# A change to a kernel

A Trainium2 kernel in raw Bass. Each change is traced through the code before it is run; then its result is given, and at the end why.

## The inputs

From the reference program:

~~~python
D_MODEL = 1024
BATCH = 1
SEQ = 256
DEPTH = 2
DEC_BATCH = 8
DEC_SEQ = 16
PAST_LEN = 256
CHUNK = 64
N_MEM = 256
EPS = 1e-6
NEG_INF = -1e30
A_HEAD_DIM = 64
D_A = D_MODEL // 4
A_HEADS = D_A // A_HEAD_DIM
A_LEFT_CHUNKS = 8
A_REACH = A_LEFT_CHUNKS * CHUNK
A_BAND = (A_LEFT_CHUNKS + 1) * CHUNK
REL_CLIP = 128
A_SCALE = A_HEAD_DIM ** -0.5
B_QK_DIM = 64
B_V_DIM = 128
D_B = D_MODEL // 2
B_HEADS = D_B // B_V_DIM
D_BQK = B_HEADS * B_QK_DIM
RET_GAMMA_EXP0 = 5.0
ROPE_BASE = 10000.0
C_CHANNELS = D_MODEL // 4
CONV_WIDTH = 31
D_MIX = D_A + D_B + C_CHANNELS
D_IN = 3 * D_A + 2 * D_BQK + 2 * D_B + 2 * C_CHANNELS
X_HEADS = 4
X_HEAD_DIM = D_MODEL // X_HEADS
D_FF = 11 * D_MODEL // 4
N_EXPERTS = 8
TOP_K = 2
D_FF_EXPERT = D_FF // 2
N_DENSE = (DEPTH + 1) // 2
N_MOE = DEPTH // 2
kernel_name = 'hybrid_streaming_encoder_step'
~~~

The reference program's inputs, by name, type and shape:

~~~text
x_prompt: float32 [1, 256, 1024]
x_sample: float32 [8, 16, 1024]
cache_attn_k: float32 [2, 8, 256, 4, 64]
cache_attn_v: float32 [2, 8, 256, 4, 64]
state_ret: float32 [2, 8, 4, 64, 128]
state_conv: float32 [2, 8, 30, 256]
cache_mem_k: float32 [2, 8, 256, 4, 256]
cache_mem_v: float32 [2, 8, 256, 4, 256]
mem_prompt: float32 [1, 256, 1024]
norm_mix_g: float32 [2, 1024]
w_in: float32 [2, 1024, 2816]
rel_bias: float32 [2, 4, 257]
ret_gn_g: float32 [2, 512]
conv_w: float32 [2, 31, 256]
conv_b: float32 [2, 256]
conv_ln_g: float32 [2, 256]
conv_ln_b: float32 [2, 256]
w_out: float32 [2, 1024, 1024]
norm_mem_g: float32 [2, 1024]
wx_q: float32 [2, 1024, 1024]
wx_k: float32 [2, 1024, 1024]
wx_v: float32 [2, 1024, 1024]
wx_o: float32 [2, 1024, 1024]
norm_ffn_g: float32 [2, 1024]
ffn_w_gate: float32 [1, 1024, 2816]
ffn_w_up: float32 [1, 1024, 2816]
ffn_w_down: float32 [1, 2816, 1024]
router_w: float32 [1, 1024, 8]
moe_w_gate: float32 [1, 8, 1024, 1408]
moe_w_up: float32 [1, 8, 1024, 1408]
moe_w_down: float32 [1, 8, 1408, 1024]
final_norm_g: float32 [1024]
~~~

## The kernel

This version passes the check below. Parts that the changes do not touch are left out, as marked.

~~~python
from contextlib import ExitStack
import numpy as np
import concourse.bass as bass
from concourse import mybir
F32 = mybir.dt.float32
ALU = mybir.AluOpType
ACT = mybir.ActivationFunctionType
AX = mybir.AxisListType
P = 128
DEPTH = 2
D = 1024
SEQ = 256
NS = 8
TS = 16
PAST = 256
NT = 3
TOK = NT * P
KC = D // P
# ... lines 19 to 24 left out
CC = 256
# ... lines 26 to 30 left out
FF = 1408
FFK = FF // P
NE = 8
# ... lines 34 to 39 stand in the diff
FF_CHUNKS = [(0, 512), (512, 512), (1024, 384)]
FF_GROUPS = [(0, 4), (4, 4), (8, 3)]
CONST = {}
# ... lines 43 to 49 stand in the diff
def constants():
    c = np.zeros((P, NCONST), np.float32)
    def put(name, a):
        o, w = CONST[name]
        c[:, o:o + w] = np.asarray(a, np.float64).reshape(P, w)
# ... lines 55 to 57 left out
    pos = np.stack([p, P + p, PAST + p % TS], 1).astype(np.float32)
# ... lines 59 to 65 left out
    ds = (p % TS)[None, :] - (p % TS)[:, None]
# ... lines 67 to 71 left out
    km = np.exp((TS - 1.0 - p % TS)[:, None] * lg[None, :])
    put("kmask", km[:, :, None] * ((p // TS)[:, None, None] == np.arange(NS)[None, None, :]))
    own = (2 * np.arange(4)[None, :] + p[:, None] // 64)
# ... lines 75 to 80 stand in the diff
    return bass.AP(tensor=ap.tensor, offset=ap.offset, ap=dims[:axis] + [[0, n]] + dims[axis:])
def steps(ap, dims):
    return bass.AP(tensor=ap.tensor, offset=ap.offset, ap=[list(ap.ap[0])] + dims)
def rows(tensor_ap, offset, dims):
    return bass.AP(tensor=tensor_ap.tensor, offset=offset, ap=dims)
T = (6, 7)
def psum_jobs():
    jobs = []
    small = [0]
    big = [0]
    def one(key, who):
        jobs.append((key, (T[small[0] % 2],), who))
        small[0] += 1
    def product(name, chunks, tiles, who):
        for c in range(chunks):
            for t in range(tiles):
                jobs.append((name + (c, t), (3 * (big[0] % 2) + t,), who))
            big[0] += 1
# ... lines 99 to 105 left out
    for l in range(DEPTH):
# ... lines 107 to 172 left out
        jobs.append((("xos", l), (0, 1), "a"))
        product(("o", l), 2, NT, "v")
# ... lines 175 to 192 stand in the diff
    out = []
    def product(name, key, l, cols, tiles):
        for c, (c0, w) in enumerate(cols):
            for half in range(2):
                out.append((name, "rows", (l, 4 * half, 4, c0, w), key + (c, 0 if half == 0 else tiles - 1)))
    full = [(0, 512), (512, 512)]
    for l in range(DEPTH):
# ... lines 200 to 208 left out
        for r in range(5):
            if r < 4:
                for n in (2 * r, 2 * r + 1):
                    out.append(("cache_mem_k", "mem", (l, n), ("kTs", l, n, 3)))
            if r >= 1:
# ... lines 214 to 227 stand in the diff
    INDEX = {key: i for i, (key, _, _) in enumerate(JOBS)}
    DRAIN, PREV, _last, _n = {}, {}, {}, {"a": 0, "v": 0}
    for key, banks, who in JOBS:
# ... lines 231 to 235 left out
    BANK = {key: banks for key, banks, _ in JOBS}
    SLABS = slabs()
    with ExitStack() as ctx:
        def sem(name):
            return ctx.enter_context(nc.semaphore(name))
        total = [0]
        def sb(name, width):
            total[0] += width
            return ctx.enter_context(nc.sbuf_tensor(name, [P, width], F32))
        bank = [ctx.enter_context(nc.psum_tensor(f"bank{i}", [P, 512], F32)) for i in range(8)]
# ... lines 246 to 249 left out
        ring = sb("ring", R * SLAB)
# ... lines 251 to 254 left out
        gT = sb("gT", 48)
# ... lines 256 to 261 left out
        bc_cb = sb("bc_cb", CC)
        comb = sb("comb", NT * NE)[:, :].rearrange("p (t e) -> p t e", t=NT)
# ... lines 264 to 269 stand in the diff
            def __init__(self):
                self.at = 0
            def take(self, w):
                self.at += w
                assert self.at <= arena_w, (self.at, arena_w)
                return arena[:, self.at - w:self.at]
        def cut(ap, **k):
            names = list(k)
            s = "p (" + " ".join(names) + " w) -> p " + " ".join(names) + " w"
            return ap.rearrange(s, **k)
# ... lines 280 to 284 left out
        at0 = m.at
# ... lines 286 to 292 left out
        m.at = at0
# ... lines 294 to 298 left out
        m.at = max(end_a, end_b)
        ktA = m.take(4 * 512).rearrange("p (n b k) -> p n b k", n=4, b=2)
        s0 = m.take(16 * BV).rearrange("p (j h v) -> p j h v", j=4, h=BH)
# ... lines 302 to 312 stand in the diff
        htok = cut(n_.take(NT * D), t=NT)
        qx = cut(n_.take(NT * D), t=NT)
# ... lines 315 to 323 left out
        gated = cut(f.take(NT * 512), t=NT)
        acts = cut(f.take(2 * NT * 512), s=2 * NT)
        actT = cut(f.take(FFK * TOK), k=FFK)
# ... lines 327 to 333 stand in the diff
        rstd8 = sb("rstd8", NT * 4)[:, :].rearrange("p (t j) -> p t j", t=NT)
        lnag = sb("lnag", 8)
# ... lines 336 to 339 left out
        def const(name):
            off, w = CONST[name]
            return cst[:, off:off + w]
        ident = const("ident")
# ... lines 344 to 348 left out
        kdec = const("kdec").rearrange("p (t h) -> p t h", t=2)
        kmask = const("kmask").rearrange("p (h n) -> p h n", h=BH)
# ... lines 351 to 356 stand in the diff
        s_const = sem("constants_in")
        s_x = sem("x_in")
# ... lines 359 to 401 left out
        s_xexp = sem("cross_exp_ready")
        s_xp = sem("cross_p_ready")
# ... lines 404 to 415 stand in the diff
            def did(self, instruction, signal=None):
                s = self.own if signal is None else signal
                instruction.then_inc(s, 1)
                self.count[id(s)] = self.count.get(id(s), 0) + 1
                self.last = (s, self.count[id(s)])
            def emptied(self, instruction, *key):
                assert DRAIN[key][0] == self.who, key
                self.did(instruction, emptied[self.who])
                assert self.count[id(emptied[self.who])] == DRAIN[key][1], key
            def settle(self):
                self.eng.wait_ge(*self.last)
        def ready_x(eng, n, t):
            l, k = divmod(n, 3)
# ... lines 429 to 443 stand in the diff
                if how == "rows":
                    l, k0, nk, c0, w = where
                    src = a[name][l].rearrange("(k p) n -> p k n", p=P)[:, k0:k0 + nk, c0:c0 + w]
                    dst = base[:, 0:nk * w].rearrange("p (k n) -> p k n", k=nk)
                elif how == "past":
# ... lines 449 to 475 stand in the diff
            def begin(*key):
                for prev in PREV[key]:
                    wait_emptied(pe, *prev)
                return bank[BANK[key][0]]
            def end(instruction, *key):
                assert JOBS[at[0]][0] == key, (JOBS[at[0]][0], key)
                at[0] += 1
                instruction.then_inc(filled, 1)
            def slab(name):
                s = at[1]
                at[1] += 1
                assert SLABS[s][0] == name, (SLABS[s], name)
                pe.wait_ge(slab_in[s % R], 16 * (s // R + 1))
                return ring[:, (s % R) * SLAB:(s % R + 1) * SLAB]
            def turn(out, src):
                return nc.tensor.transpose(out, src, ident[0:src.shape[0], 0:src.shape[0]])
            def product(key, name, left, groups, w, tiles, c, ready=None):
                for g, (k0, nk) in enumerate(groups):
                    wt = slab(name)[:, 0:nk * w].rearrange("p (k n) -> p k n", k=nk)
                    for t in range(tiles):
                        if g == 0:
                            begin(*key, c, t)
                        out = bank[BANK[key + (c, t)][0]]
                        for k in range(k0, k0 + nk):
                            if ready:
                                ready(k, t)
                            ins = nc.tensor.matmul(out[:, 0:w], left(k, t), wt[:, k - k0, :],
                                                   start=(g == 0 and k == k0),
                                                   stop=(g == len(groups) - 1 and k == k0 + nk - 1))
                        if g == len(groups) - 1:
                            end(ins, *key, c, t)
            halves = [(0, 4), (4, 4)]
            def hT_at(k, t):
# ... lines 509 to 511 left out
            def norm(n):
                for t in range(NT):
                    pe.wait_ge(s_h, NT * n + t + 1)
                    for half in range(2):
                        b = begin("hT", n, t, half)
                        for j in range(4):
                            k = 4 * half + j
# ... lines 519 to 524 stand in the diff
            end(turn(b[:, 0:48], grow[0:48, :]), "gains")
            pe.wait_ge(s_mem, 16)
            for j in range(4):
# ... lines 528 to 533 left out
            for l in range(DEPTH):
# ... lines 535 to 762 left out
                for r in range(5):
# ... lines 764 to 783 left out
                    if r >= 1:
# ... lines 785 to 793 left out
                        for n2 in range(2):
                            n = 2 * q + n2
                            mem = slab("cache_mem_v").rearrange("p (m d) -> p m d", m=2)
# ... lines 797 to 802 left out
                                                           start=(mt == 0), stop=(mt == 1))
                end(ins, "xos", l)
# ... lines 805 to 810 stand in the diff
                    b = begin("route", l)
                    for t in range(NT):
                        for k in range(KC):
# ... lines 814 to 837 stand in the diff
            st = Steps(act, "a")
            A = nc.scalar.activation
            def copy(out, in_, *key):
                wait_filled(act, *key)
                st.emptied(A(out, in_, ACT.Copy), *key)
            def squares(n):
# ... lines 844 to 849 stand in the diff
            copy(gT[:, 0:48], bank[BANK[("gains",)][0]][:, 0:48], "gains")
            for j in range(4):
# ... lines 852 to 854 left out
            for l in range(DEPTH):
# ... lines 856 to 946 left out
                A(proj[:, :, CA:CA + CC], proj[:, :, CA:CA + CC], ACT.Silu).then_inc(s_oc, 1)
# ... lines 948 to 952 left out
                for n2 in range(2):
                    dst = o["new_ret_sample"][l].rearrange("(j s) h k v -> s k j h v", s=2)[n2]
                    for j in range(4):
                        act.dma_start(dst[:, j], s0[64 * n2:64 * n2 + 64, j]).then_inc(s_st, 16)
# ... lines 957 to 1013 left out
                if l % 2:
                    act.wait_ge(s_rmax, 1)
                    for t in range(NT):
# ... lines 1017 to 1039 stand in the diff
                if t < 2:
                    act.dma_start(o["y_prompt"][0, t * P:(t + 1) * P, :], htok[:, t, :]).then_inc(s_yo, 16)
                else:
                    act.dma_start(o["y_sample"].rearrange("n t d -> (n t) d"), htok[:, t, :]).then_inc(s_yo, 16)
# ... lines 1044 to 1048 left out
        def route(dve, st):
            V = nc.vector
            def go(ins, signal=None):
                st.did(ins, signal)
                st.settle()
# ... lines 1054 to 1070 left out
            go(V.scalar_tensor_tensor(p2, h1, -2.0, p_, ALU.mult, ALU.add))
            go(V.tensor_reduce(m2, p2, AX.X, ALU.max))
            go(V.tensor_tensor(w_, p2, insert(m2, 2, NE), ALU.is_equal))
# ... lines 1074 to 1079 stand in the diff
            go(V.tensor_tensor(m2, m2, den, ALU.mult))
# ... lines 1081 to 1086 stand in the diff
            V = nc.vector
            def norm_rows(n):
                for t in range(NT):
# ... lines 1090 to 1092 left out
            def norm_T(n):
                norm_rows(n)
                l, k = divmod(n, 3)
                for t in range(NT):
                    for half in range(2):
                        wait_filled(dve, "hT", n, t, half)
                        if n == 0 and t == 0 and half == 0:
                            wait_emptied(dve, "gains")
                        g0 = 16 * k + 8 * l + 4 * half
# ... lines 1102 to 1105 left out
            def add_x(name, l, *pre):
                for c in range(2):
                    for t in range(NT):
                        key = (name, l) + pre + (c, t)
# ... lines 1110 to 1115 stand in the diff
            for l in range(DEPTH):
                norm_T(3 * l)
                st.did(V.memset(up[:, :, 0:30], 0.0))
# ... lines 1119 to 1240 left out
                for j in range(4):
                    wait_filled(dve, "xs", l, j)
# ... lines 1243 to 1247 left out
                for t in range(2):
                    wait_emptied(dve, "xs", l, 2 * t + 1)
# ... lines 1250 to 1271 left out
                    st.did(V.tensor_scalar(pxs[:, r % 2, :], pxs[:, r % 2, :], ss, None, ALU.mult), s_xp)
                add_x("o", l)
# ... lines 1274 to 1291 stand in the diff
            st.settle()
            for t in range(NT):
                st.did(V.tensor_tensor(htok[:, t, :], htok[:, t, :], fgain, ALU.mult), s_y)
        @block.gpsimd
        def _(pool):
# ... lines 1297 to 1316 left out
            def load(l):
                pool.dma_start(cwr[0:31, :], a["conv_w"][l]).then_inc(s_cw, 16)
                pool.dma_start(cwr[31:32, :], a["conv_b"][l:l + 1]).then_inc(s_cw, 16)
# ... lines 1320 to 1330 left out
                for dst, name, w in ((bc_gn, "ret_gn_g", BH * BV), (bc_cg, "conv_ln_g", CC), (bc_cb, "conv_ln_b", CC)):
                    pool.dma_start(dst[:, :], rows(a[name], l * w, [[0, P], [1, w]])).then_inc(s_bc, 16)
                for n2 in range(2):
                    src = a["state_ret"][l].rearrange("(j s) h k v -> s k j h v", s=2)[n2]
                    for j in range(4):
                        pool.dma_start(s0[64 * n2:64 * n2 + 64, j], src[:, j]).then_inc(s_s0, 16)
            for l in range(DEPTH):
# ... lines 1338 to 1345 left out
                pool.dma_start(o["new_conv_prompt"][l, 0], proj[98:128, 1, CA:CA + CC]).then_inc(s_outp, 16)
                pool.dma_start(o["new_conv_sample"][l, :, 0:14, :], a["state_conv"][l, :, 16:30, :]).then_inc(s_outp, 16)
                pool.dma_start(o["new_conv_sample"][l, :, 14:30, :], proj[:, 2, CA:CA + CC]).then_inc(s_outp, 16)
# ... lines 1349 to 1407 left out
            pool.dma_start(fgain, rows(a["final_norm_g"], 0, [[0, P], [1, D]])).then_inc(s_fg, 16)
# ... lines 1409 to 1438 left out
~~~

## The check

Each version is built for the chip and then run in the instruction-level simulator with its race detector on. The run must end, and the outputs must be finite and agree with the reference within bounds. A version can fail by a data race, a semaphore race, a deadlock, NaN or inf, wrong values, a read of memory that it has not written, or a refusal by the build. The simulator fills memory that was never written with NaN and refuses most reads of bytes that still belong to an earlier tile.

## Change 1, to the kernel above

~~~diff
--- before.py
+++ after.py
@@ -34,6 +34,7 @@
 RLEN = 400
 RPAD = 143
 R = 4
+RF = 6
 SLAB = 2048
 GAMMA = [1.0 - 2.0 ** (-(5.0 + h)) for h in range(BH)]
 IN_CHUNKS = [(2304, 512), (0, 512), (512, 512), (1024, 512), (1536, 512), (2048, 256)]
@@ -43,7 +44,8 @@
 _at = 0
 for _name, _width in (("ident", P), ("cos", NT * 2 * 32), ("sin", NT * 2 * 32), ("decay", BH * 256),
                       ("decay_s", BH * P), ("qdec", BH * TS), ("kdec", 2 * BH), ("kmask", BH * NS),
-                      ("smask", 4 * P), ("cmask", P), ("minus_half", 4)):
+                      ("smask", 4 * P), ("cmask", P), ("minus_half", 4),
+                      ("before", P), ("ones", P), ("slots", P)):
     CONST[_name] = (_at, _width)
     _at += _width
 NCONST = _at
@@ -75,6 +77,9 @@
     put("smask", np.where(own[:, :, None] == (p // TS)[None, None, :], 0.0, NEG))
     put("cmask", np.where((p[:, None] < CHUNK) & (p[None, :] >= CHUNK), NEG, 0.0))
     put("minus_half", np.full((P, 4), -0.5))
+    put("before", p[:, None] < p[None, :])
+    put("ones", np.ones((P, P)))
+    put("slots", np.broadcast_to(p[None, :], (P, P)))
     return c
 def insert(ap, axis, n):
     dims = [list(d) for d in ap.ap]
@@ -175,18 +180,7 @@
         norm(3 * l + 2)
         if l % 2:
             one(("route", l), "v")
-        for e in range(NE if l % 2 else 2):
-            for c in range(4):
-                if c < 3:
-                    for kind in ("gate", "up"):
-                        for t in range(NT):
-                            jobs.append(((kind, l, e, c, t), (3 * (kind == "up") + t,), "a" if kind == "gate" else "v"))
-                if c:
-                    for t in range(NT):
-                        one(("aT", l, e, c - 1, t), "a")
-            for c in range(2):
-                for t in range(NT):
-                    jobs.append((("down", l, e, c, t), (3 * c + t,), "v"))
+            one(("pos", l), "v")
         big[0] = 0
     return jobs
 def slabs():
@@ -214,14 +208,49 @@
                 for n in (2 * r - 2, 2 * r - 1):
                     out.append(("cache_mem_v", "mem", (l, n), ("xpTs", l, r) if r < 4 else ("xos", l)))
         product("wx_o", ("o", l), l, full, NT)
-        for e in range(NE if l % 2 else 2):
-            for c, (c0, w) in enumerate(FF_CHUNKS):
-                for kind in ("gate", "up"):
-                    for half in range(2):
-                        out.append((kind, "ff", (l, e, 4 * half, 4, c0, w), (kind, l, e, c, 0 if half == 0 else NT - 1)))
-            for c in range(2):
-                for g, (k0, nk) in enumerate(FF_GROUPS):
-                    out.append(("down", "ffd", (l, e, k0, nk, 512 * c), ("down", l, e, c, 0 if g < 2 else NT - 1)))
+    return out
+def dense_jobs():
+    jobs, small = [], 0
+    for c in range(4):
+        if c < 3:
+            for kind in ("gate", "up"):
+                jobs += [((kind, c, t), (3 * (kind == "up") + t,), "a" if kind == "gate" else "v") for t in range(NT)]
+        if c:
+            for t in range(NT):
+                jobs.append((("aT", c - 1, t), (T[small % 2],), "a"))
+                small += 1
+    jobs += [(("down", c, t), (3 * c + t,), "v") for c in range(2) for t in range(NT)]
+    return jobs
+def dense_slabs():
+    out = []
+    for c, (c0, w) in enumerate(FF_CHUNKS):
+        for kind in ("gate", "up"):
+            for half in range(2):
+                out.append((kind, 4 * half, 4, c0, w, (kind, c, 0 if half == 0 else NT - 1)))
+    for c in range(2):
+        for g, (k0, nk) in enumerate(FF_GROUPS):
+            out.append(("down", k0, nk, 512 * c, 512, ("down", c, 0 if g < 2 else NT - 1)))
+    return out
+def routed_jobs():
+    jobs = [(("gather", 0), (6,), "v"), (("gather", 1), (7,), "v"), (("ST",), (6,), "a")]
+    for c in range(3):
+        for kind in ("gate", "up"):
+            jobs += [((kind, c, "first"), (), None), ((kind, c), (2 * (kind == "up") + c % 2,), "a" if kind == "gate" else "v")]
+        if c:
+            jobs.append((("aT", c - 1), (T[c % 2],), "a"))
+    jobs += [(("down", 0, 0), (), None), (("down", 0, 1), (), None), (("aT", 2), (T[1],), "a"), (("down", 0), (4,), "a"),
+             (("down", 1, 0), (), None), (("down", 1, 1), (), None), (("down", 1), (5,), "a")]
+    jobs += [(("scatter", c, t), ((0, 1, 2, 3, 6, 7)[3 * c + t],), "v") for c in range(2) for t in range(NT)]
+    return jobs
+def routed_slabs():
+    out = []
+    for c, (c0, w) in enumerate(FF_CHUNKS):
+        for kind in ("gate", "up"):
+            out.append((kind, 0, 4, c0, w, (kind, c, "first")))
+            out.append((kind, 4, 4, c0, w, (kind, c)))
+    for c in range(2):
+        for g, (k0, nk) in enumerate(FF_GROUPS):
+            out.append(("down", k0, nk, 512 * c, 512, ("down", c, g) if g < 2 else ("down", c)))
     return out
 def hybrid_encoder(nc, a, o, scratch):
     JOBS = psum_jobs()
@@ -264,6 +293,13 @@
         rw = sb("rw", KC * NE)[:, :].rearrange("p (k e) -> p k e", k=KC)
         rt = sb("rt", 8 * NT * NE)
         small = sb("small", 128)
+        mask = sb("chosen", NT * NE)[:, :].rearrange("p (t e) -> p t e", t=NT)
+        posm = sb("slot_of", NT * NE)[:, :].rearrange("p (t e) -> p t e", t=NT)
+        over = sb("over", NE * NT)[:, :].rearrange("p (e t) -> p e t", e=NE)
+        table = sb("table", NE * 2 * NT)[:, :].rearrange("p (e j) -> p e j", e=NE)
+        cur = sb("current", 2 * NT)[:, :]
+        full = sb("full", 4)[:, :]
+        flag = ctx.enter_context(nc.sbuf_tensor("largest_group", [P, 2], mybir.dt.int32))
         arena_w = (nc.sbuf_bytes_remaining() if callable(nc.sbuf_bytes_remaining) else nc.sbuf_bytes_remaining) // 4 - 128
         arena = ctx.enter_context(nc.sbuf_tensor("arena", [P, arena_w], F32))
         class Plan:
@@ -302,11 +338,12 @@
         kd = cut(m.take(2 * 256), t=2)
         spr = ktA.rearrange("p n b k -> p (n b k)")[:, 0:BH * BV]
         cw = cut(m.take(2 * 32), b=2)
-        cwr = m.take(CC)
-        cbufr = cut(m.take(2 * CC), g=2)
         up = cut(m.take(2 * (SEQ + 30)), b=2)
         us = m.take(2 * NS * 46).rearrange("p (b n w) -> p b n w", b=2, n=NS)
-        conv = cut(m.take(2 * TOK), b=2)
+        conv_ = m.take(2 * TOK)
+        conv = cut(conv_, b=2)
+        cwr = conv_[:, 0:CC]
+        cbufr = cut(conv_[:, CC:3 * CC], g=2)
         sig = proj[:, :, CB:CB + CC]
         rtmp = m.take(2 * 256)
         n_ = Plan()
@@ -327,7 +364,18 @@
         memtok = cut(arena[:, at0:at0 + 2 * D], t=2)
         grow = arena[:, at0 + 2 * D:at0 + 2 * D + P]
         relx = arena[:, at0 + 2 * D + P:at0 + 2 * D + P + RLEN]
-        fgain = arena[:, at0:at0 + D]
+        slot4 = f.take((RF - R) * SLAB)
+        end_dense = f.at
+        f.at = NT * D
+        hTe = cut(f.take(KC * P), k=KC)
+        S = cut(f.take(NT * P), t=NT)
+        ST = cut(f.take(NT * P), t=NT)
+        gated_e = cut(f.take(2 * 512), s=2)
+        acts_e = cut(f.take(2 * 512), s=2)
+        actT_e = cut(f.take(FFK * P), k=FFK)
+        Y = f.take(D)
+        assert f.at <= end_dense - (RF - R) * SLAB
+        fgain = arena[:, end_dense:end_dense + D]
         gnt = rtmp
         bnst = sb("bnst", 24)
         bnag = sb("bnag", NT * 8)[:, :].rearrange("p (t j) -> p t j", t=NT)
@@ -351,6 +399,7 @@
         smask = const("smask").rearrange("p (r k) -> p r k", r=4)
         cmask = const("cmask")
         minus_half = const("minus_half")
+        before, ones, slots = const("before"), const("ones"), const("slots")
         filled = sem("psum_filled")
         emptied = {"a": sem("psum_emptied_by_scalar"), "v": sem("psum_emptied_by_vector")}
         slab_in = [sem(f"slab_in{i}") for i in range(R)]
@@ -404,12 +453,74 @@
         s_rmax = sem("router_max_ready")
         s_rexp = sem("router_exp_ready")
         s_comb = sem("combine_ready")
+        s_mask = sem("chosen_ready")
+        s_cur = sem("current_row_ready")
+        s_S = sem("slot_matrix_ready")
+        s_flag = sem("largest_group_ready")
+        s_over = sem("overflow_row_ready")
+        s_xlast = sem("last_x_ready")
         s_y = sem("y_ready")
         def wait_filled(eng, *key):
             eng.wait_ge(filled, INDEX[key] + 1)
         def wait_emptied(eng, *key):
             who, n = DRAIN[key]
             eng.wait_ge(emptied[who], n)
+        class Loop:
+            def __init__(self, name, jobs, slabs, n):
+                self.jobs, self.slabs, self.n = jobs, slabs, n
+                self.index = {key: i for i, (key, _, _) in enumerate(jobs)}
+                self.bank = {key: banks for key, banks, _ in jobs}
+                self.filled = sem(name + "_filled")
+                self.emptied = {"a": sem(name + "_emptied_by_scalar"), "v": sem(name + "_emptied_by_vector")}
+                self.slab_in = [sem(f"{name}_slab_in{i}") for i in range(RF)]
+                self.per, self.drain, last = {"a": 0, "v": 0}, {}, {}
+                for key, banks, who in jobs:
+                    if who:
+                        self.per[who] += 1
+                        self.drain[key] = (who, self.per[who])
+                    for b in banks:
+                        last[b] = key
+                self.prev = {}
+                for key, banks, _ in jobs:
+                    self.prev[key] = [(last[b], True) if b not in self.prev else (self.prev[b], False) for b in banks]
+                    for b in banks:
+                        self.prev[b] = key
+                assert len(slabs) % RF == 0
+            def prime(self, instruction, who=None):
+                if who:
+                    instruction.then_inc(self.emptied[who], self.per[who])
+                else:
+                    instruction.then_inc(self.filled, len(self.jobs))
+            def wait_filled(self, eng, i, *key, back=0):
+                per = len(self.jobs)
+                eng.wait_ge(self.filled, i * per + (per * (1 - back) + self.index[key] + 1))
+            def wait_emptied(self, eng, i, *key, back=0):
+                who, k = self.drain[key]
+                eng.wait_ge(self.emptied[who], i * self.per[who] + (self.per[who] * (1 - back) + k))
+            def begin(self, pe, i, *key):
+                for prev, back in self.prev[key]:
+                    self.wait_emptied(pe, i, *prev, back=int(back))
+                return bank[self.bank[key][0]]
+            def emptied_by(self, instruction, *key):
+                instruction.then_inc(self.emptied[self.drain[key][0]], 1)
+            def slot(self, s):
+                k = s % RF
+                return ring[:, k * SLAB:(k + 1) * SLAB] if k < R else slot4[:, (k - R) * SLAB:(k - R + 1) * SLAB]
+            def stream(self, sp, gate, up_, down):
+                with sp.Fori(0, self.n) as i:
+                    for s, (kind, k0, nk, c0, w, _) in enumerate(self.slabs):
+                        t_ = {"gate": gate, "up": up_, "down": down}[kind]
+                        src = t_[bass.ds(i, 1), :, k0:k0 + nk, c0:c0 + w].rearrange("e p k n -> p (e k) n")
+                        dst = self.slot(s)[:, 0:nk * w].rearrange("p (k n) -> p k n", k=nk)
+                        self.wait_filled(sp, i, *self.slabs[(s - RF) % len(self.slabs)][5], back=int(s < RF))
+                        sp.dma_start(dst, src).then_inc(self.slab_in[s % RF], 16)
+            def slab(self, pe, i, s):
+                kind, _, nk, _, w, _ = self.slabs[s]
+                pe.wait_ge(self.slab_in[s % RF], i * (16 * len(self.slabs) // RF) + 16 * (s // RF + 1))
+                return self.slot(s)[:, 0:nk * w].rearrange("p (k n) -> p k n", k=nk)
+        half_ffn = Loop("ffn", dense_jobs(), dense_slabs(), 2)
+        routed = Loop("routed", routed_jobs(), routed_slabs(), NE)
+        overflow = Loop("overflow", dense_jobs(), dense_slabs(), NE)
         class Steps:
             def __init__(self, eng, who):
                 self.eng, self.own, self.count, self.last, self.who = eng, s_own[who], {}, None, who
@@ -429,15 +540,29 @@
             if n == 0:
                 eng.wait_ge(s_x, 32)
             elif n == 3 * DEPTH:
-                wait_emptied(eng, "down", l - 1, NE - 1, 1, t)
+                eng.wait_ge(s_xlast, 1)
             elif k == 0:
-                wait_emptied(eng, "down", l - 1, 1, 1, t)
+                half_ffn.wait_emptied(eng, half_ffn.n - 1, "down", 1, t)
             else:
                 wait_emptied(eng, ("out", "o")[k - 1], l, 1, t)
         block = ctx.enter_context(nc.Block())
         @block.sync
         def _(sp):
+            at_layer = [s for s, sl in enumerate(SLABS) if sl[0] == "w_in" and sl[2][0] == 1][0]
+            def ffn(w):
+                sp_gate = a["ffn_w_gate"][w].rearrange("(k p) (h n) -> h p k n", p=P, h=2)
+                sp_up = a["ffn_w_up"][w].rearrange("(k p) (h n) -> h p k n", p=P, h=2)
+                sp_down = a["ffn_w_down"][w].rearrange("(h k p) n -> h p k n", p=P, h=2)
+                return sp_gate, sp_up, sp_down
+            def moe(w):
+                return [a["moe_w_" + k][w].rearrange("e (k p) n -> e p k n", p=P) for k in ("gate", "up", "down")]
             for s, (name, how, where, _) in enumerate(SLABS):
+                if s == at_layer:
+                    wait_filled(sp, "o", 0, 1, NT - 1)
+                    half_ffn.stream(sp, *ffn(0))
+                if at_layer <= s < at_layer + R:
+                    key = half_ffn.slabs[len(half_ffn.slabs) - RF + s % R][5]
+                    half_ffn.wait_filled(sp, half_ffn.n - 1, *key)
                 if s >= R:
                     wait_filled(sp, *SLABS[s - R][3])
                 base = ring[:, (s % R) * SLAB:(s % R + 1) * SLAB]
@@ -449,27 +574,20 @@
                     l, g = where
                     src = a[name][l, 4 * g:4 * g + 4].rearrange("n (k p) h d -> p (n k) (h d)", p=P)
                     dst = base.rearrange("p (j d) -> p j d", j=8)
-                elif how == "mem":
+                else:
                     l, n = where
                     src = a[name][l, n].rearrange("(m p) h d -> p m (h d)", p=P)
                     dst = base.rearrange("p (j d) -> p j d", j=2)
-                elif how == "ff":
-                    l, e, k0, nk, c0, w = where
-                    if l % 2:
-                        t_, q0_ = a["moe_w_" + name][l // 2, e], c0
-                    else:
-                        t_, q0_ = a["ffn_w_" + name][l // 2], e * FF + c0
-                    src = t_.rearrange("(k p) n -> p k n", p=P)[:, k0:k0 + nk, q0_:q0_ + w]
-                    dst = base[:, 0:nk * w].rearrange("p (k n) -> p k n", k=nk)
-                else:
-                    l, e, k0, nk, c0 = where
-                    if l % 2:
-                        t_, r0 = a["moe_w_down"][l // 2, e], k0
-                    else:
-                        t_, r0 = a["ffn_w_down"][l // 2], e * FFK + k0
-                    src = t_.rearrange("(k p) n -> p k n", p=P)[:, r0:r0 + nk, c0:c0 + 512]
-                    dst = base[:, 0:nk * 512].rearrange("p (k n) -> p k n", k=nk)
                 sp.dma_start(dst, src).then_inc(slab_in[s % R], 16)
+            wait_filled(sp, "o", 1, 1, NT - 1)
+            routed.stream(sp, *moe(0))
+            sp.wait_ge(s_flag, 1)
+            largest = sp.value_load(flag[0:1, 0:1], min_val=0, max_val=TOK)
+            with sp.If(largest > P):
+                routed.wait_filled(sp, NE - 1, "down", 1)
+                overflow.stream(sp, *moe(0))
+            with sp.Else():
+                sp.wait_ge(s_flag, 1)
         @block.tensor
         def _(pe):
             at = [0, 0]
@@ -519,6 +637,93 @@
                             ins = turn(b[:, j * P:(j + 1) * P], htok[:, t, k * P:(k + 1) * P])
                         end(ins, "hT", n, t, half)
                 wait_emptied(pe, "hT", n, NT - 1, 1)
+            def dense_steps(L):
+                with pe.Fori(0, L.n) as i:
+                    at_ = [0]
+                    def product(kind, c, left, groups, w):
+                        for g, (k0, nk) in enumerate(groups):
+                            wt = L.slab(pe, i, at_[0])
+                            at_[0] += 1
+                            for t in range(NT):
+                                if g == 0:
+                                    L.begin(pe, i, kind, c, t)
+                                out = bank[L.bank[(kind, c, t)][0]]
+                                for k in range(k0, k0 + nk):
+                                    ins = nc.tensor.matmul(out[:, 0:w], left(k, t), wt[:, k - k0, :],
+                                                           start=(g == 0 and k == k0),
+                                                           stop=(g == len(groups) - 1 and k == k0 + nk - 1))
+                                if g == len(groups) - 1:
+                                    ins.then_inc(L.filled, 1)
+                    for c in range(4):
+                        if c < 3:
+                            product("gate", c, hT_at, halves, FF_CHUNKS[c][1])
+                            product("up", c, hT_at, halves, FF_CHUNKS[c][1])
+                        if c:
+                            for t in range(NT):
+                                L.wait_emptied(pe, i, "up", c - 1, t)
+                                b = L.begin(pe, i, "aT", c - 1, t)
+                                for j in range(FF_GROUPS[c - 1][1]):
+                                    ins = turn(b[:, j * P:(j + 1) * P],
+                                               acts[:, NT * ((c - 1) % 2) + t, j * P:(j + 1) * P])
+                                ins.then_inc(L.filled, 1)
+                    L.wait_emptied(pe, i, "aT", 2, NT - 1)
+                    for c in range(2):
+                        product("down", c, lambda k, t: actT[:, k, t * P:(t + 1) * P], FF_GROUPS, 512)
+            def routed_steps():
+                L = routed
+                with pe.Fori(0, NE) as i:
+                    at_ = [0]
+                    def group(kind, c, left, g, groups, w):
+                        wt = L.slab(pe, i, at_[0])
+                        at_[0] += 1
+                        k0, nk = groups[g]
+                        if g == 0:
+                            L.begin(pe, i, kind, c)
+                        out = bank[L.bank[(kind, c)][0]]
+                        for k in range(k0, k0 + nk):
+                            ins = nc.tensor.matmul(out[:, 0:w], left[:, k, :], wt[:, k - k0, :],
+                                                   start=(k == 0), stop=(g == len(groups) - 1 and k == k0 + nk - 1))
+                        ins.then_inc(L.filled, 1)
+                    def turn_acts(c):
+                        L.wait_emptied(pe, i, "up", c)
+                        b = L.begin(pe, i, "aT", c)
+                        for j in range(FF_GROUPS[c][1]):
+                            ins = turn(b[:, j * P:(j + 1) * P], acts_e[:, c % 2, j * P:(j + 1) * P])
+                        ins.then_inc(L.filled, 1)
+                    pe.wait_ge(s_S, i + 1)
+                    for g in range(2):
+                        b = L.begin(pe, i, "gather", g)
+                        for j in range(4):
+                            k = 4 * g + j
+                            for t in range(NT):
+                                ins = nc.tensor.matmul(b[:, j * P:(j + 1) * P], htok[:, t, k * P:(k + 1) * P],
+                                                       S[:, t, :], start=(t == 0), stop=(t == NT - 1))
+                        ins.then_inc(L.filled, 1)
+                    b = L.begin(pe, i, "ST")
+                    for t in range(NT):
+                        ins = turn(b[:, t * P:(t + 1) * P], S[:, t, :])
+                    ins.then_inc(L.filled, 1)
+                    L.wait_emptied(pe, i, "gather", 1)
+                    for c in range(3):
+                        for kind in ("gate", "up"):
+                            for g in range(2):
+                                group(kind, c, hTe, g, halves, FF_CHUNKS[c][1])
+                        if c:
+                            turn_acts(c - 1)
+                    L.wait_emptied(pe, i, "aT", 1)
+                    group("down", 0, actT_e, 0, FF_GROUPS, 512)
+                    group("down", 0, actT_e, 1, FF_GROUPS, 512)
+                    turn_acts(2)
+                    L.wait_emptied(pe, i, "aT", 2)
+                    group("down", 0, actT_e, 2, FF_GROUPS, 512)
+                    for g in range(3):
+                        group("down", 1, actT_e, g, FF_GROUPS, 512)
+                    for c in range(2):
+                        L.wait_emptied(pe, i, "down", c)
+                        for t in range(NT):
+                            b = L.begin(pe, i, "scatter", c, t)
+                            nc.tensor.matmul(b[:, :], ST[:, t, :], Y[:, c * 512:(c + 1) * 512],
+                                             start=True, stop=True).then_inc(L.filled, 1)
             pe.wait_ge(s_const, 16)
             pe.wait_ge(s_gain, 48)
             b = begin("gains")
@@ -805,6 +1010,7 @@
                 wait_emptied(pe, "xos", l)
                 for c in range(2):
                     product(("o", l), "wx_o", oT_at, halves, 512, NT, c)
+                (routed if l % 2 else half_ffn).prime(turn(bank[7][:, 0:P], ident))
                 norm(3 * l + 2)
                 if l % 2:
                     pe.wait_ge(s_rw, 16)
@@ -814,24 +1020,29 @@
                             ins = nc.tensor.matmul(b[:, t * NE:(t + 1) * NE], hT_at(k, t), rw[:, k, :],
                                                    start=(k == 0), stop=(k == KC - 1))
                     end(ins, "route", l)
-                for e in range(NE if l % 2 else 2):
-                    for c in range(4):
-                        if c < 3:
-                            w = FF_CHUNKS[c][1]
-                            product(("gate", l, e), "gate", hT_at, halves, w, NT, c)
-                            product(("up", l, e), "up", hT_at, halves, w, NT, c)
-                        if c:
-                            for t in range(NT):
-                                wait_emptied(pe, "up", l, e, c - 1, t)
-                                b = begin("aT", l, e, c - 1, t)
-                                for j in range(FF_GROUPS[c - 1][1]):
-                                    ins = turn(b[:, j * P:(j + 1) * P],
-                                               acts[:, NT * ((c - 1) % 2) + t, j * P:(j + 1) * P])
-                                end(ins, "aT", l, e, c - 1, t)
-                    wait_emptied(pe, "aT", l, e, 2, NT - 1)
-                    for c in range(2):
-                        product(("down", l, e), "down", lambda k, t: actT[:, k, t * P:(t + 1) * P],
-                                FF_GROUPS, 512, NT, c)
+                    pe.wait_ge(s_mask, 1)
+                    b = begin("pos", l)
+                    for t in range(NT):
+                        for j in range(t + 1):
+                            nc.tensor.matmul(b[:, t * NE:(t + 1) * NE], before if j == t else ones, mask[:, j, :],
+                                             start=(j == 0), stop=(j == t))
+                    for t in range(NT):
+                        ins = nc.tensor.matmul(b[:, NT * NE:(NT + 1) * NE], ones, mask[:, t, :],
+                                               start=(t == 0), stop=(t == NT - 1))
+                    end(ins, "pos", l)
+                    routed_steps()
+                    pe.wait_ge(s_flag, 1)
+                    largest = pe.value_load(flag[0:1, 0:1], min_val=0, max_val=TOK)
+                    with pe.If(largest > P):
+                        routed.wait_emptied(pe, NE - 1, "scatter", 1, NT - 1)
+                        overflow.prime(turn(bank[7][:, 0:P], ident))
+                        dense_steps(overflow)
+                    with pe.Else():
+                        pe.wait_ge(s_flag, 1)
+                else:
+                    dense_steps(half_ffn)
+                    half_ffn.wait_emptied(pe, half_ffn.n - 1, "aT", 2, NT - 1)
+                    half_ffn.wait_emptied(pe, half_ffn.n - 1, "down", 1, NT - 1)
             assert at == [len(JOBS), len(SLABS)]
         @block.scalar
         def _(act):
@@ -844,6 +1055,42 @@
                 for t in range(NT):
                     ready_x(act, n, t)
                     st.did(A(htok[:, t, :], x[:, t, :], ACT.Square, accum_out=stat[:, t:t + 1]), s_sq)
+            def dense_steps(L):
+                with act.Fori(0, L.n) as i:
+                    for c in range(4):
+                        if c < 3:
+                            w = FF_CHUNKS[c][1]
+                            for t in range(NT):
+                                L.wait_emptied(act, i, "up", (c - 1) % 3, t, back=int(c == 0))
+                                L.wait_filled(act, i, "gate", c, t)
+                                L.emptied_by(A(gated[:, t, 0:w], bank[t][:, 0:w], ACT.Silu), "gate", c, t)
+                        if c:
+                            k0, nk = FF_GROUPS[c - 1]
+                            for t in range(NT):
+                                L.wait_filled(act, i, "aT", c - 1, t)
+                                L.emptied_by(A(actT[:, k0:k0 + nk, t * P:(t + 1) * P],
+                                               bank[L.bank[("aT", c - 1, t)][0]][:, 0:nk * P].rearrange(
+                                                   "p (k n) -> p k n", k=nk), ACT.Copy), "aT", c - 1, t)
+            def routed_steps():
+                L = routed
+                with act.Fori(0, NE) as i:
+                    def copy(out, w, *key):
+                        L.wait_filled(act, i, *key)
+                        L.emptied_by(A(out, bank[L.bank[key][0]][:, 0:w], ACT.Copy), *key)
+                    def turned(c):
+                        k0, nk = FF_GROUPS[c]
+                        copy(actT_e[:, k0:k0 + nk, :].rearrange("p k n -> p (k n)"), nk * P, "aT", c)
+                    copy(ST.rearrange("p t n -> p (t n)"), NT * P, "ST")
+                    for c in range(3):
+                        w = FF_CHUNKS[c][1]
+                        L.wait_emptied(act, i, "up", (0, 1, 0)[c], back=int(c < 2))
+                        L.wait_filled(act, i, "gate", c)
+                        L.emptied_by(A(gated_e[:, c % 2, 0:w], bank[L.bank[("gate", c)][0]][:, 0:w], ACT.Silu), "gate", c)
+                        if c:
+                            turned(c - 1)
+                    turned(2)
+                    for c in range(2):
+                        copy(Y[:, c * 512:(c + 1) * 512], 512, "down", c)
             act.dma_start(x[:, 0:2, :], a["x_prompt"].rearrange("b (t p) d -> p (b t) d", p=P)).then_inc(s_x, 16)
             act.dma_start(x[:, 2, :], a["x_sample"].rearrange("n t d -> (n t) d")).then_inc(s_x, 16)
             act.dma_start(memtok, a["mem_prompt"].rearrange("b (t p) d -> p (b t) d", p=P)).then_inc(s_mem, 16)
@@ -1017,23 +1264,19 @@
                         ins = A(rtv(1)[:, t, :], rtv(0)[:, t, :], ACT.Exp, bias=stat[:, 8 + t:9 + t],
                                 accum_out=stat[:, 12 + t:13 + t])
                         st.did(ins, s_rexp)
-                for e in range(NE if l % 2 else 2):
-                    for c in range(4):
-                        if c < 3:
-                            w = FF_CHUNKS[c][1]
-                            for t in range(NT):
-                                if (l, e, c) != (0, 0, 0):
-                                    pe_, pc = (e, c - 1) if c else ((e - 1, 2) if e else (1, 2))
-                                    pl = l if (c or e) else l - 1
-                                    wait_emptied(act, "up", pl, pe_, pc, t)
-                                wait_filled(act, "gate", l, e, c, t)
-                                st.emptied(A(gated[:, t, 0:w], bank[t][:, 0:w], ACT.Silu), "gate", l, e, c, t)
-                        if c:
-                            k0, nk = FF_GROUPS[c - 1]
-                            for t in range(NT):
-                                copy(actT[:, k0:k0 + nk, t * P:(t + 1) * P],
-                                     bank[BANK[("aT", l, e, c - 1, t)][0]][:, 0:nk * P].rearrange(
-                                         "p (k n) -> p k n", k=nk), "aT", l, e, c - 1, t)
+                if l % 2:
+                    routed.prime(A(full[:, 0:1], minus_half[:, 0:1], ACT.Copy), "a")
+                    routed_steps()
+                    act.wait_ge(s_flag, 1)
+                    largest = act.value_load(flag[0:1, 0:1], min_val=0, max_val=TOK)
+                    with act.If(largest > P):
+                        overflow.prime(A(full[:, 0:1], minus_half[:, 0:1], ACT.Copy), "a")
+                        dense_steps(overflow)
+                    with act.Else():
+                        act.wait_ge(s_flag, 1)
+                else:
+                    half_ffn.prime(A(full[:, 0:1], minus_half[:, 0:1], ACT.Copy), "a")
+                    dense_steps(half_ffn)
                 squares(3 * l + 3)
             for t in range(NT):
                 act.wait_ge(s_y, t + 1)
@@ -1074,6 +1317,7 @@
             go(V.tensor_tensor(w_, w_, order, ALU.mult))
             go(V.tensor_reduce(mw, w_, AX.X, ALU.max))
             go(V.tensor_tensor(h2, w_, insert(mw, 2, NE), ALU.is_equal))
+            go(V.tensor_tensor(mask, h1, h2, ALU.add), s_mask)
             go(V.tensor_tensor(den, m1, m2, ALU.add))
             go(V.reciprocal(den, den))
             go(V.tensor_tensor(m1, m1, den, ALU.mult))
@@ -1081,6 +1325,21 @@
             go(V.tensor_tensor(h1, h1, insert(m1, 2, NE), ALU.mult))
             go(V.tensor_tensor(h2, h2, insert(m2, 2, NE), ALU.mult))
             go(V.tensor_tensor(comb, h1, h2, ALU.add), s_comb)
+            wait_filled(dve, "pos", 1)
+            b = bank[BANK[("pos", 1)][0]]
+            go(V.tensor_reduce(full[:, 1:2], b[:, NT * NE:(NT + 1) * NE], AX.X, ALU.max))
+            st.emptied(V.scalar_tensor_tensor(posm, b[:, 0:NT * NE].rearrange("p (t e) -> p t e", t=NT), 1.0, mask,
+                                              ALU.add, ALU.mult), "pos", 1)
+            st.settle()
+            go(V.tensor_scalar(posm, posm, 1.0, None, ALU.subtract))
+            for t in range(NT):
+                st.did(V.tensor_scalar(S[:, t, :], slots, posm[:, t, 0:1], None, ALU.is_equal), s_S if t == 2 else None)
+            st.did(V.tensor_copy(flag[:, 0:1], full[:, 1:2]), s_flag)
+            go(V.memset(table, -1.0))
+            st.did(V.tensor_copy(table[:, :, 0:NT], comb.rearrange("p t e -> p e t")))
+            st.did(V.tensor_copy(table[:, 0:NE - 1, NT:2 * NT], posm[:, :, 1:NE].rearrange("p t e -> p e t")))
+            go(V.tensor_scalar(over, posm.rearrange("p t e -> p e t"), P - 0.5, None, ALU.is_ge))
+            go(V.tensor_tensor(over, over, comb.rearrange("p t e -> p e t"), ALU.mult))
         @block.vector
         def _(dve):
             st = Steps(dve, "v")
@@ -1110,6 +1369,55 @@
                         wait_filled(dve, *key)
                         xs = x[:, t, c * 512:(c + 1) * 512]
                         st.emptied(V.tensor_tensor(xs, bank[BANK[key][0]][:, :], xs, ALU.add), *key)
+            def dense_steps(L):
+                with dve.Fori(0, L.n) as i:
+                    if L is overflow:
+                        L.wait_emptied(dve, i, "up", 2, NT - 1, back=1)
+                        V.tensor_copy(cur[:, 0:NT], over[:, bass.ds(i, 1), :].rearrange("p e t -> p (e t)")).then_inc(s_over, 1)
+                        dve.wait_ge(s_over, i + 1)
+                    for c, (c0, w) in enumerate(FF_CHUNKS):
+                        for t in range(NT):
+                            if c >= 2:
+                                L.wait_filled(dve, i, "aT", c - 2, t)
+                            L.wait_filled(dve, i, "up", c, t)
+                            L.wait_emptied(dve, i, "gate", c, t)
+                            sc = cur[:, t:t + 1] if L is overflow else 1.0
+                            L.emptied_by(V.scalar_tensor_tensor(acts[:, NT * (c % 2) + t, 0:w], bank[3 + t][:, 0:w], sc,
+                                                                gated[:, t, 0:w], ALU.mult, ALU.mult), "up", c, t)
+                    for c in range(2):
+                        for t in range(NT):
+                            L.wait_filled(dve, i, "down", c, t)
+                            xs = x[:, t, c * 512:(c + 1) * 512]
+                            L.emptied_by(V.tensor_tensor(xs, bank[3 * c + t][:, :], xs, ALU.add), "down", c, t)
+            def routed_steps():
+                L = routed
+                with dve.Fori(0, NE) as i:
+                    L.wait_emptied(dve, i, "scatter", 1, NT - 1, back=1)
+                    V.tensor_copy(cur, table[:, bass.ds(i, 1), :].rearrange("p e j -> p (e j)")).then_inc(s_cur, 1)
+                    for g in range(2):
+                        L.wait_filled(dve, i, "gather", g)
+                        g0 = 16 * 2 + 8 + 4 * g
+                        L.emptied_by(V.tensor_tensor(
+                            hTe[:, 4 * g:4 * g + 4, :], bank[L.bank[("gather", g)][0]][:, :].rearrange(
+                                "p (k n) -> p k n", k=4), insert(gT[:, g0:g0 + 4], 2, P), ALU.mult), "gather", g)
+                    L.wait_filled(dve, i, "ST")
+                    dve.wait_ge(s_cur, i + 1)
+                    for t in range(NT):
+                        ins = V.tensor_scalar(S[:, t, :], slots, cur[:, NT + t:NT + t + 1], None, ALU.is_equal)
+                    ins.then_inc(s_S, 1)
+                    for c, (c0, w) in enumerate(FF_CHUNKS):
+                        L.wait_filled(dve, i, "up", c)
+                        L.wait_emptied(dve, i, "gate", c)
+                        if c == 2:
+                            L.wait_filled(dve, i, "aT", 0)
+                        L.emptied_by(V.tensor_tensor(acts_e[:, c % 2, 0:w], bank[L.bank[("up", c)][0]][:, 0:w],
+                                                     gated_e[:, c % 2, 0:w], ALU.mult), "up", c)
+                    for c in range(2):
+                        for t in range(NT):
+                            L.wait_filled(dve, i, "scatter", c, t)
+                            xs = x[:, t, c * 512:(c + 1) * 512]
+                            L.emptied_by(V.scalar_tensor_tensor(xs, bank[L.bank[("scatter", c, t)][0]][:, :],
+                                                                cur[:, t:t + 1], xs, ALU.mult, ALU.add), "scatter", c, t)
             dve.wait_ge(s_relr, 16)
             st.did(V.tensor_copy(relx[0:8, 0:RPAD], relx[0:8, RPAD:RPAD + 1].to_broadcast([8, RPAD])), s_relx)
             dve.wait_ge(s_const, 16)
@@ -1274,18 +1582,20 @@
                 norm_T(3 * l + 2)
                 if l % 2:
                     route(dve, st)
-                for e in range(NE if l % 2 else 2):
-                    for c, (c0, w) in enumerate(FF_CHUNKS):
-                        for t in range(NT):
-                            if c >= 2:
-                                wait_filled(dve, "aT", l, e, c - 2, t)
-                            wait_filled(dve, "up", l, e, c, t)
-                            wait_emptied(dve, "gate", l, e, c, t)
-                            sc = comb[:, t, e:e + 1] if l % 2 else 1.0
-                            st.emptied(V.scalar_tensor_tensor(acts[:, NT * (c % 2) + t, 0:w], bank[3 + t][:, 0:w], sc,
-                                                              gated[:, t, 0:w], ALU.mult, ALU.mult),
-                                       "up", l, e, c, t)
-                    add_x("down", l, e)
+                    routed.prime(V.memset(full[:, 2:3], 0.0), "v")
+                    routed_steps()
+                    dve.wait_ge(s_flag, 1)
+                    largest = dve.value_load(flag[0:1, 0:1], min_val=0, max_val=TOK)
+                    with dve.If(largest > P):
+                        overflow.prime(V.memset(full[:, 2:3], 0.0), "v")
+                        dense_steps(overflow)
+                        overflow.wait_emptied(dve, NE - 1, "down", 1, NT - 1)
+                    with dve.Else():
+                        routed.wait_emptied(dve, NE - 1, "scatter", 1, NT - 1)
+                    V.memset(full[:, 2:3], 0.0).then_inc(s_xlast, 1)
+                else:
+                    half_ffn.prime(V.memset(full[:, 2:3], 0.0), "v")
+                    dense_steps(half_ffn)
             n = 3 * DEPTH
             norm_rows(n)
             dve.wait_ge(s_fg, 16)
~~~

### Trace

1. Hunks in order.
 - Constants: `RF = 6`; three 128-wide constants `before`, `ones`, `slots`.
 - Job and slab lists: FFN entries leave `psum_jobs`/`slabs`; `("pos", l)` joins; dense and routed lists appear.
 - SBUF: small tiles `mask`, `posm`, `over`, `table`, `cur`, `full`, `flag`; `cwr` and `cbufr` move into `conv_`; arena gains `slot4`, `hTe`, `S`, `ST`, `gated_e`, `acts_e`, `actT_e`, `Y`; `fgain` moves.
 - `Loop`: nine semaphores each, three instances; `ready_x` retargeted.
 - Sync, PE, ACT and DVE: FFN becomes runtime loops; the routed layer gathers 128 slots per expert, and an `If` runs a dense overflow pass.

2. Space and layout. `f.at = NT*D` shows scratch following `htok` at 3072. Dense: gated ends at 4608, acts at 7680, actT at 11904, `slot4` at 16000. Routed: hTe ends at 4096, S 4480, ST 4864, gated_e 5888, acts_e 6912, actT_e 8320, Y 9344. The assert needs 9344 <= 11904, which holds. Tile growth is about 516 words; the m plan gives back 768. The arena's total cannot be formed.

3. Does priming give the right first-trip values? Dense has 33 jobs: 18 gate/up, 9 aT, 6 down. PE adds 33 to `filled`. A `back=1` wait at i=0 asks for index+1 <= 33, met by the prime; a `back=0` wait asks for 33+index+1, met only by the real job. At i=1 each grows by 33. Each counter is incremented by one engine, so no other increment can satisfy these waits.

4. Streamed slots. Dense and routed each hold 18 slabs over 6 slots, so 3 per slot and 48 counts a trip. `slab` waits for 16, 32, 48 on trip 0 and 64 on trip 1. Slab 0 of trip 1 waits for slab 12's reader through `back=1`, and slab 6 for slab 0's. A slot's next DMA follows the PE read of the former load, so its semaphore has one DMA in flight. After `half_ffn`, main slot `s % R` waits for the key of slab 12+slot, its last user.

5. Routed PE order against `routed_jobs`: gather 0, gather 1, ST, gate0 first/full, up0, gate1, up1, aT0, gate2, up2, aT1, down0 g0 and g1, aT2, down0, three for down1, six scatters. The code emits exactly this order. ACT drains ST, gate0, gate1, aT0, gate2, aT1, aT2, down0, down1: nine in list order. DVE drains two gathers, three ups, six scatters: eleven in list order.

6. Banks on a middle trip. Gate uses 0,1,0; up 2,3,2; down 4,5; scatters 0,1,2,3,6,7. Gather0 in bank 6 waits for the prior scatter (1,1), ST for gather0, aT1 for ST, scatter (1,1) for aT1. Bank 7 runs gather1, aT0, aT2, scatter (1,2). The open down0 accumulation sits in bank 4 while aT2 writes bank 7, so its written bits survive.

7. Do a loop's first bank uses ignore main-list drains? Prime satisfies `begin` at i=0, but PE first does `pe.wait_ge(s_S, i + 1)`; DVE raises `s_S` after draining `pos`. `norm` ended with a wait on the last hT drain. For the dense loop that same wait, cumulative on "v", covers the `o` sums. On leaving, PE waits for aT 2 and down 1.

8. `gated_e` looks short: for c=0 ACT waits for `up` 0 of the prior trip, while half 0 was last read by up2. Does ACT overwrite early? ACT first copies ST of trip i; PE's ST waits for gather0's DVE drain of trip i, which follows up2 of trip i-1 in DVE's FIFO. That chain orders it. For c=2 it waits for this trip's up0, correctly.

9. Other reuse. `acts_e` half 0 at c=2 waits for aT0 filled. Half 0 on the next trip follows DVE's wait on scatters, later than aT2. Y and ST rewrites wait for later PE jobs than the scatters that read them. S is rewritten after `wait_filled(..."ST")`, later than both gathers.

10. `cur`: DVE waits for its own last scatter drain, copies row i, then `dve.wait_ge(s_cur, i + 1)` precedes every use. Row i holds comb of expert i and positions of expert i+1. Route builds expert 0's S, giving `s_S`=1; trip 7 uses row 7's -1 positions and raises 9, harmlessly. `table` is memset and settled, then filled, and a later settle covers the fills.

11. Arithmetic. `before[k,m]` is k<m, and `ones` covers earlier tiles, so PSUM holds the count of earlier choosers. `(pos+1)*mask-1` gives -1 for non-choosers. Gather contracts tokens against S and DVE applies gain base 40+4g, matching `16 * k + 8 * l + 4 * half`. Scatter contracts slots and multiplies by comb. The overflow row is comb where position >= 127.5, hence exactly the tokens that S drops. Every scalar is a [P,1] fp32 operand; one PSUM input per DVE op.

12. Residual x. Scatter adds on the next trip follow the loop-head wait on the last scatter. Dense adds follow PE gate and up jobs that waited for the old down drains. The branch ends with drain waits, then `s_xlast`, which `ready_x` requires at n=6. All engines branch on the same `flag`, read after `s_flag`.

13. Overflow entry: PE waits for the last routed scatter before rewriting bank 7 by its prime; sync waits for `down` 1, after all weight reads. The layer prime also writes bank 7, right after the `o` product; the last bank-7 drain before it lies in left-out lines, though PE has waited for `xos` emptied.

14. Moved aliases. `cwr`/`cbufr` are loaded by pool into `conv_`, and `slot4` and `fgain` cover 11904–17024. The waits in `load`, the conv writers and the `s0` offset are in left-out lines. No printed line shows a collision, nor rules one out.

15. No printed line fails. The riskiest new access is ACT's write of `gated_e` half 0, closed by gather0's drain through ST. The residual risk is a race at the aliases of step 14. The forecast is a pass.

Verdict before the run: it passes the check (chance of passing: 72 in 100).

### Result

The version passed the check.

## Why change 1 passed

A near version failed with a data race:

~~~text
RaceCondition: Single-core race (core 0)
WRITE(current) without proper synchronization with prior op READ(current) which is DVE instruction #709, but this WRITE is only synchronized with DVE instructions through #705.
[cut]
~~~

From that version to this one:

~~~diff
--- before.py
+++ after.py
@@ -1373,4 +1373,5 @@
                 with dve.Fori(0, L.n) as i:
                     if L is overflow:
+                        L.wait_emptied(dve, i, "up", 2, NT - 1, back=1)
                         V.tensor_copy(cur[:, 0:NT], over[:, bass.ds(i, 1), :].rearrange("p e t -> p (e t)")).then_inc(s_over, 1)
                         dve.wait_ge(s_over, i + 1)
@@ -1392,4 +1393,5 @@
                 L = routed
                 with dve.Fori(0, NE) as i:
+                    L.wait_emptied(dve, i, "scatter", 1, NT - 1, back=1)
                     V.tensor_copy(cur, table[:, bass.ds(i, 1), :].rearrange("p e j -> p (e j)")).then_inc(s_cur, 1)
                     for g in range(2):
~~~

The new buffer `cur` (SBUF name "current") is rewritten at the head of each trip while earlier reads may be pending. In `routed_steps` the six scatter sums read `cur[:, t:t + 1]` as their scalar. The next trip starts with `V.tensor_copy(cur, table[...])`, again on DVE.

The near version lacked both head waits. There, DVE's last semaphore evidence about its own work came through PE: the scatters follow `turn_acts(2)`, which waits for `up` 2, so nothing confirmed the scatters' own reads. The message says this: WRITE(current) after READ by DVE #709, synchronized only through #705. The likely pair is the routed copy and a scatter of the trip before; the ids are not tied to lines.

`L.wait_emptied(dve, i, "scatter", 1, NT - 1, back=1)` closes it: 11 at trip 0, met by the prime, then 22 at trip 1, reached when trip 0's last scatter finishes.

In the overflow loop the down products already follow all `up` drains, so later trips are ordered. Its added wait matters at trip 0: it asks for 9, met by the prime memset of 15, which DVE issues after the routed scatters. The rule that a same-engine write after read on DVE needs synchronization comes from the message. The Trainium skill calls VectorE strict FIFO and shows only read-after-write failing. Chip: not run.

The trace in hindsight. The forecast was right. Step 10 decided it with "DVE waits for its own last scatter drain". It did not examine the overflow copy at trip 0 against the routed reads, and step 15 named `gated_e` as the riskiest access instead of `cur`.

Step 11, "Every scalar is a [P,1] fp32 operand", is false: `1.0` and `P - 0.5` are immediates. Step 12, "All engines branch on the same `flag`", is false: the diff adds the branch on four, sync, PE, ACT and DVE, and none on Pool.

Steps 13 and 14 rested on left-out lines. The pass settles the space total, and under the simulator the `conv_`, `slot4` and `fgain` aliases. Whether the overflow branch was taken is not shown.

To carry over. When a runtime loop rewrites a small per-trip row at its head, check that a semaphore wait there covers the previous trip's last reader, even on the same engine, and that the first trip's wait covers a loop run before it that used the same row.
